# A change to a kernel

A Trainium2 kernel in raw Bass. Each change is traced through the code before it is run; then its result is given, and at the end why.

## The inputs

From the reference program:

~~~python
D_MODEL = 1024
BATCH = 1
SEQ = 256
DEPTH = 1
GRID_W = 64
CTX_LEN = 256
RMS_EPS = 1e-6
SHORT_CONV = 3
D_HYENA = 512
HYENA_ORDER = 2
HYENA_EMB_BANDS = 16
HYENA_EMB_DIM = 1 + 2 * HYENA_EMB_BANDS
HYENA_FILTER_HIDDEN = 64
HYENA_DECAY_TARGET = 1e-2
HYENA_MIN_DECAY = math.log(HYENA_DECAY_TARGET) / 1.5
HYENA_MAX_DECAY = math.log(HYENA_DECAY_TARGET) / 0.3
MLSTM_HEADS = 4
MLSTM_HEAD_DIM = 128
D_MLSTM = MLSTM_HEADS * MLSTM_HEAD_DIM
MLSTM_CHUNK = 128
N_BRANCHES = 2
HY_COLS = (HYENA_ORDER + 1) * D_HYENA
ML_COLS = 4 * D_MLSTM
GATE_COLS = 4 * MLSTM_HEADS
MERGE_COLS = N_BRANCHES * D_MODEL
ML_START = HY_COLS
GATE_START = ML_START + ML_COLS
MERGE_START = GATE_START + GATE_COLS
D_IN_PROJ = MERGE_START + MERGE_COLS
N_EXPERTS = 16
EC_CAPACITY_FACTOR = 2
D_FF_EXPERT = 2 * D_MODEL
DEPTH_2 = 2
HEAD_DIM = 64
ATTN_GROUPS = ((128, 1), (512, 4), (2048, 16))
N_GROUPS = len(ATTN_GROUPS)
HEADS_PER_GROUP = 6
N_ATTN_HEADS = N_GROUPS * HEADS_PER_GROUP
def setup_inputs(seed=0):
    out = dict(first_inputs(seed))
    for name, value in second_inputs(seed + 1).items():
        if name != "x":
            out[name + "_2"] = value
    return out
def setup_inputs(seed=0):
    import zlib
    import numpy as np
    out = dict(_drawn_inputs(seed))
    spreads = {}
    factors = {'b_ada': 3.164,
     'norm_mix_g': 8.0,
     'norm_ffn_g': 38.953,
     'hy_f_b1': 8.0,
     'hy_f_w2': 2.803,
     'hy_f_b2': 7.081,
     'hy_f_w3': 2.897,
     'ml_norm_g': 64.0,
     'rel_bias_2': 8.0,
     'b_in_2': 8.0,
     'ctx': 8.0,
     'c_ctx': 8.0,
     'b_in': 4.856,
     'ml_conv': 8.0,
     'w_branch_ml': 2.889,
     'final_norm_g': 2.704}
    for name, (base, spread) in spreads.items():
        noise = np.random.default_rng([zlib.crc32(name.encode()), seed]).standard_normal(out[name].shape)
        drawn = base * np.exp(spread * noise) if base else spread * noise
        out[name] = __import__('jax').numpy.asarray(drawn.astype(out[name].dtype))
    for name, factor in factors.items():
        out[name] = (out[name] * factor).astype(out[name].dtype)
    return out
~~~

## The kernel

This version passes the check below. Parts that the changes do not touch are left out, as marked.

~~~python
from contextlib import ExitStack
import numpy as np
import concourse.bass as bass
from concourse import mybir
F32 = mybir.dt.float32
F32R = mybir.dt.float32r
ACT = mybir.ActivationFunctionType
ALU = mybir.AluOpType
AX = mybir.AxisListType
P = 128
T = 256
D = 1024
KD = D // P
# ... lines 14 to 25 left out
EXPERTS, CAP, FF = 16, 32, 2048
NFFT = 511
EPS = 1e-6
BIG = 1e4
AH, AD, NG = 18, 64, 3
# ... lines 31 to 36 left out
ALPHA = (2 * DEPTH_2) ** 0.25
LN_EPS = 1e-5
NEG = -1e30
C_ADA, C_NMIX, C_NFFN, C_BIN, C_BMERGE = 0, 48, 56, 64, 92
D_HYC, D_MLC, D_MLG, D_C, D_CC, D_HSKIP = 0, 36, 60, 64, 72, 80
E_QKA, E_QKR, E_GG = 0, 18, 34
# ... lines 43 to 48 stand in the diff
    def add(self, name, n, engines="V"):
        self.first[name] = len(self.engine)
        for i in range(n):
            e = engines[i % len(engines)]
            self.per[e] += 1
            self.engine.append(e)
            self.count.append(self.per[e])
    def add_pairs(self, name, n):
        self.add(name, 2 * n, "V")
        for i in range(n):
            u = self.at(name, 2 * i)
            self.count[u], self.count[u + 1] = self.count[u + 1], self.count[u]
    def freed_before(self, u, v):
        for w in range(u + 1, v):
            if self.engine[w] == self.engine[u]:
                self.count[w] -= 1
        self.count[u] = self.count[v] - 1
    def at(self, name, i=0):
        return self.first[name] + i
def norm_units(units, name, turned, early):
    units.add(name, 3, "V")
    if turned:
        units.add(f"{turned}.0", 2, "V")
    units.add(f"{name}.last", 1, "V")
    units.freed_before(units.at(name, early), units.at(f"{name}.last"))
    if turned:
        units.add(f"{turned}.1", 2, "V")
def layer_units(units, l):
    if l == 0:
        units.add(f"xT{l}.0", 2, "V")
        units.add(f"xT{l}.1", 2, "V")
    units.add(f"va{l}", 6, "V")
# ... lines 81 to 194 left out
def kernel_program(nc, a, k, out):
    U = plan_units()
    with ExitStack() as ctx:
        def sb(name, cols, rows=P):
            return ctx.enter_context(nc.sbuf_tensor(name + "_sb", [rows, cols], F32))
        def sem(name):
            return ctx.enter_context(nc.semaphore(name))
        bank = [ctx.enter_context(nc.psum_tensor(f"bank{i}", [P, 512], F32)) for i in range(8)]
        arena_r = {}
        with ExitStack() as places:
            def part_tensor(name, cols):
                return places.enter_context(nc.sbuf_tensor(name + "_parts", [P, cols], F32R))
# ... lines 207 to 221 left out
        sm = sb("sm", 640)
# ... lines 223 to 237 left out
        x3 = x[:].rearrange("p (t d) -> p t d", t=2)
# ... lines 239 to 287 left out
        fnorm = region(16048, D)
        acc = region(21552, 2, D)
        sgs = region(23616, 2, P)
        sgT = region(23872, T)
# ... lines 292 to 295 left out
        ysb = region(26152, T)
# ... lines 297 to 306 left out
        va = region(4608, 2, AH * AD)
# ... lines 308 to 326 left out
        hTp = tuple(v.rearrange("p k t -> p (k t)").rearrange("p (k s t) -> p k s t", k=KD // 2, s=2)
# ... lines 328 to 470 left out
        halves, half_at, n_part = [], {}, 0
# ... lines 472 to 517 left out
        def halves_by(name, i=0):
            return sum(h[2] <= U.at(name, i) for h in halves)
# ... lines 520 to 526 left out
        def part(n, hi, t=ring_r):
# ... lines 528 to 537 left out
        def wait_emptied(eng, name, n=None):
            last = {}
# ... lines 540 to 550 left out
        def _(sp):
# ... lines 552 to 566 left out
            for n, (parts, last) in enumerate(slots):
                if n >= RING:
                    if n == S_OUT:
                        sp.wait_ge(s["unit_done"], U.at("bc5", 1) + 1)
                        for h in range(2):
                            sp.dma_start(part(N_PRE + h, 0, arena),
                                         by_k(a["w_out"][0])[:, 4 * h:4 * h + 4, 512:D]).then_inc(s["out_landed"], 16)
                    sp.wait_ge(s["unit_done"], slots[n - RING][1] + 1)
                load(n, parts)
                if n == S_ADA[0, 1]:
                    sp.dma_start(win.rearrange("p a b c -> p (a b c)"), k["win"]).then_inc(s["win_landed"], 16)
                    sp.dma_start(x3, a["x"][0].rearrange("(t p) d -> p t d", p=P)).then_inc(s["x_landed"], 16)
# ... lines 579 to 592 left out
            sp.wait_ge(s["unit_done"], U.at("out1.last") + 1)
            for j in (7, 8, 9):
                expert_load(0, j, place_of(j))
            wait_emptied(sp, "out1.last")
# ... lines 597 to 604 left out
            for j in range(11, 2 * PER_EXPERT):
                sp.wait_ge(s["slots_used"], (EXPERTS - 2) * PER_EXPERT + place_of(j) - XRING + 3)
                expert_load(EXPERTS - 2 + j // PER_EXPERT, j % PER_EXPERT, place_of(j))
            for n, (src, _, _, _) in enumerate(halves):
                if n < RING:
                    sp.wait_ge(s["slots_used"], EXPERTS * PER_EXPERT - XRING + len(first_place) + EXPERT_RING[n] + 1)
                elif halves[n - RING][3]:
                    sp.wait_ge(s["slots_used"], EXPERTS * PER_EXPERT + halves[n - RING][3])
# ... lines 613 to 615 left out
                for l in range(DEPTH_2):
                    i = n - half_at["va", l] - RING
                    if n == (RING - 1 if l == 0 else half_at["ff", 0] + RING + 3):
                        if l == 0:
                            sp.wait_ge(s["slots_used"], EXPERTS * PER_EXPERT)
# ... lines 621 to 633 left out
                    if n == half_at["mixo", l] + RING - 1:
                        for dst, w in ((ln1[:, 0], "ln1_g_2"), (ln1[:, 1], "ln1_b_2")):
                            sp.dma_start(dst, spread_row(a[w], l * D, D)).then_inc(s["ln1_landed"], 16)
                    if n == half_at["ff", l] + RING:
                        for dst, w in ((ln2[:, 0], "ln2_g_2"), (ln2[:, 1], "ln2_b_2")):
                            sp.dma_start(dst, spread_row(a[w], l * D, D)).then_inc(s["ln2_landed"], 16)
            for i in range(4):
                t, h = divmod(i, 2)
                sp.wait_ge(s["y_ready"], i + 1)
                sp.dma_start(out[0, t * P:(t + 1) * P, 512 * h:512 * h + 512],
                             x3[:, t, 512 * h:512 * h + 512]).then_inc(s["out_saved"], 16)
# ... lines 645 to 647 left out
        def _(pool):
# ... lines 649 to 680 left out
            for n in range(len(halves)):
                pool.wait_ge(s["hi_ready"], n + 1)
                low, high = half(n, ring_r)
                g.tensor_tensor(low, half(n)[0], high.bitcast(F32), ALU.subtract).then_inc(s["lo_ready"], 1)
        @block.scalar
        def _(act):
            A = nc.scalar
            chain = [0]
            def link(ins):
                chain[0] += 1
                ins.then_inc(s["act_step"], 1)
                act.wait_ge(s["act_step"], chain[0])
            def take(name, i=0):
                u = U.at(name, i)
                assert U.engine[u] == "A", name
                act.wait_ge(s["unit_done"], u + 1)
                return bank[u % 8]
            def give(ins):
                ins.then_inc(s["freed_act"], 1)
            def root(k, dst, src):
                act.wait_ge(s["var_ready"], k)
                A.activation(dst, src, ACT.Sqrt).then_inc(s["sqrt_ready"], 1)
# ... lines 703 to 842 left out
            for h in range(HEADS):
# ... lines 844 to 847 left out
                for t in range(2):
                    b = take(f"inter{h}.{t}")
                    if h:
                        act.wait_ge(s["freed_dve"], U.count[U.at(f"num{h - 1}.{t}")])
# ... lines 852 to 868 left out
            root(2, sm[:, 40:48], sm[:, 32:40])
# ... lines 870 to 886 left out
            root(3, sm[:, 8:10], sm[:, 4:6])
# ... lines 888 to 890 left out
            def expert(e, last=False):
                act.wait_ge(s["slots_used"], e * PER_EXPERT + 4)
                A.activation(sact, bank[0][:], ACT.Silu).then_inc(s["a_read"], 1)
                if last:
                    return
                act.wait_ge(s["slots_used"], e * PER_EXPERT + 12)
                A.copy(ysb, bank[0][:, 0:T]).then_inc(s["y_evac"], 1)
            with act.Fori(0, EXPERTS - 1) as e:
                expert(e)
            expert(EXPERTS - 1, True)
            high_made = [0]
            def high_parts(count):
                for n in range(high_made[0], min(count, len(halves))):
# ... lines 904 to 911 stand in the diff
                return take(name, i)
            def set_aside(name, i, c=None):
                high_parts(halves_by(name, 2 * i + 1) + AHEAD)
                for j in range(2):
                    u, n = U.at(name, 2 * i + j), folds[0]
                    folds[0] += 1
# ... lines 918 to 920 left out
                    A.activation(spare[:, n % 3], bank[u % 8][:, T:2 * T], ACT.Identity,
                                 bias=0.0 if c is None else colC[:, c + j:c + j + 1]).then_inc(s["spared"], 1)
            def take_folded(name, i=0, c=None):
# ... lines 924 to 926 left out
                act.wait_ge(s["folded"], folds[0])
                return bank[u % 8]
            def next_root(n):
                nroot[0] += 1
                root(nroot[0], sm[:, 8:8 + n], sm[:, 0:n])
            def high_x(name, t):
                for i in range(2):
                    u = U.at(f"{name}.{t}", i)
                    act.wait_ge(s["unit_done"], u + 1)
                    A.copy(hTp[i][:, :, 0, t * P:(t + 1) * P],
                           bank[u % 8][:].rearrange("p (k t) -> p k t", k=4)).then_inc(s["x_hi"], 1)
            def norm_root(t):
                nroot[0] += 1
# ... lines 940 to 955 stand in the diff
                    def softmax_exp():
                        act.wait_ge(s["sc_ready"], HPG * l + j + 1)
                        A.activation(sc[:, 0:3], sc[:, 0:3], ACT.Exp, bias=sm[:, 58:59], accum_out=sm[:, 60:61])
                        A.activation(sc[:, 3:9], sc[:, 3:9], ACT.Exp, bias=sm[:, 59:60],
                                     accum_out=sm[:, 61:62]).then_inc(s["exp_done"], 1)
# ... lines 961 to 974 left out
                for i in range(8):
                    b = take_folded(f"gr{l}.{i}", 0, l * P + E_GG + 2 * i)
                    if i >= 2:
                        act.wait_ge(s["freed_dve"], U.count[U.at(f"yrT{l}.{i - 2}")])
                    give(A.activation(gtmp[:, i % 2], b[:], ACT.Silu))
                high_parts(halves_by(f"mixA{l}", 3) + AHEAD)
# ... lines 981 to 987 stand in the diff
                for i in range(2, NF // 2):
                    b = take_folded(f"ffg{l}.{i}")
                    if i < 4:
                        act.wait_ge(s["freed_dve"], U.count[U.at(f"ffun{l}", i - 2)])
                    else:
                        act.wait_ge(s["freed_dve"], U.count[U.at(f"ffu{l}.{i - 2}")])
                    give(A.activation(gtmp[:, i % 2], b[:], ACT.Silu))
                    set_aside(f"ffu{l}.{i}", 0)
                high_parts(halves_by(f"down{l}.last") + AHEAD)
                norm_parts(f"xT{l + 1}" if l < DEPTH_2 - 1 else None)
        @block.vector
        def _(dve):
            V = nc.vector
            chain = [0]
            def link(ins):
                chain[0] += 1
                ins.then_inc(s["dve_step"], 1)
                dve.wait_ge(s["dve_step"], chain[0])
            def take(name, i=0):
                u = U.at(name, i)
                assert U.engine[u] == "V", name
                dve.wait_ge(s["unit_done"], u + 1)
                return bank[u % 8]
            def give(ins):
                ins.then_inc(s["freed_dve"], 1)
            def tt(o, i0, i1, op=ALU.mult):
                return V.tensor_tensor(o, i0, i1, op)
            def stt(o, i0, sc, i1, op0, op1):
                return V.scalar_tensor_tensor(o, i0, sc, i1, op0, op1)
            def inv_root(k, var, rt, inv):
                dve.wait_ge(s["sqrt_ready"], k)
                link(V.reciprocal(inv, rt))
            give(V.tensor_copy(colB[:, 0:80], take("pack_b")[:, 0:80]))
            dve.wait_ge(s["freed_dve"], U.count[U.at("pack_b")])
            dve.sem_inc(s["cols_ready"], 1)
            def sine_arg(b, col, dst, tmp):
# ... lines 1024 to 1026 left out
                link(V.tensor_scalar(tmp, dst, 1 / (2 * np.pi), magic, ALU.mult, ALU.add))
# ... lines 1028 to 1035 left out
            dve.sem_inc(s["freed_dve"], 1)
# ... lines 1037 to 1044 left out
            dve.sem_inc(s["freed_dve"], 1)
            bn = sm[:, 64:64 + 48].rearrange("p (t h c) -> p t h c", t=4, h=2)
# ... lines 1047 to 1084 left out
            dve.wait_ge(s["freed_dve"], U.count[U.at("reltab")])
            dve.sem_inc(s["rel_ready"], 1)
            ada_row(0, 3)
            def ada_columns(batch):
# ... lines 1089 to 1092 left out
                dve.wait_ge(s["freed_dve"], U.count[U.at(f"adacol{batch}", 3)])
# ... lines 1094 to 1124 left out
            tt(hx_pair[1], modulated, hx_pair[0].bitcast(F32), ALU.subtract).then_inc(s["x_split"], 1)
# ... lines 1126 to 1137 left out
            def conv(k, dst, wc, stride, rows, last_unit):
                dve.wait_ge(s["freed_act"], U.count[last_unit])
# ... lines 1140 to 1167 left out
            tt(hc_pair[1], modulated, hc_pair[0].bitcast(F32), ALU.subtract).then_inc(s["c_split"], 1)
            gate_weights = w_gate[:].rearrange("p (k c) -> p k c", k=KD)
            link(V.tensor_copy(wg_pair[0], gate_weights))
            tt(wg_pair[1], gate_weights, wg_pair[0].bitcast(F32), ALU.subtract).then_inc(s["wg_split"], 1)
# ... lines 1172 to 1184 left out
            dve.sem_inc(s["freed_dve"], 1)
# ... lines 1186 to 1194 left out
            dve.wait_ge(s["freed_dve"], U.count[U.at("crow", 1)])
# ... lines 1196 to 1203 left out
            dve.wait_ge(s["freed_dve"], U.count[U.at("xrow", 1)])
# ... lines 1205 to 1214 left out
            dve.sem_inc(s["freed_dve"], 1)
# ... lines 1216 to 1225 left out
            for first, sums in ((0, folded_z), (4, folded_x)):
# ... lines 1227 to 1229 left out
                tt(late, late, early, ALU.subtract).then_inc(s["z_folded"], 1)
# ... lines 1231 to 1241 left out
            dve.sem_inc(s["freed_dve"], 1)
            def w_distance(h):
# ... lines 1244 to 1257 left out
                dve.sem_inc(s["freed_dve"], 1)
            for h in range(HEADS):
# ... lines 1260 to 1266 left out
                for t in range(2):
                    b = take(f"num{h}.{t}")
                    dve.wait_ge(s["freed_act"], U.count[U.at(f"inter{h}.{t}")])
                    give(tt(NUM[:, t, h], b[:, 0:258].rearrange("p (d c) -> p d c", d=2), tmpB[:, t], ALU.add))
            def spectrum(o):
# ... lines 1272 to 1275 left out
                if o:
                    wait_emptied(dve, "hT")
                    link(V.tensor_copy(yb_pair[0], YB))
                    tt(yb_pair[1], YB, yb_pair[0].bitcast(F32), ALU.subtract).then_inc(s["yb_split"], 1)
                    dve.wait_ge(s["unit_done"], U.at("yo0", 1) + 1)
                for f in range(2):
# ... lines 1282 to 1289 left out
                    dve.wait_ge(s["freed_dve"], U.count[U.at(f"uf{o}", 2 * f + 1)])
                dve.sem_inc(s["y_spec"], 1)
            spectrum(0)
            dve.wait_ge(s["freed_dve"], U.count[U.at("num3.1")])
# ... lines 1294 to 1313 left out
            for i in range(2):
# ... lines 1315 to 1322 left out
                dve.wait_ge(s["freed_dve"], U.count[U.at("yo0", i)])
# ... lines 1324 to 1337 left out
            for i in range(2):
                b = take("yo1", i)[:].rearrange("p (c s t) -> p c s t", c=2, s=2)
                c = slice(2 * i, 2 * i + 2)
# ... lines 1341 to 1348 left out
                link(tt(b[:, :, 1], b[:, :, 1], terms[:, :, 1], ALU.subtract))
                V.tensor_copy(high[:, :, P:T], b[:, :, 0])
                link(V.tensor_copy(high[:, :, P - 1::-1], b[:, :, 1]))
                tt(low[:, :, P:T], b[:, :, 0], high[:, :, P:T].bitcast(F32), ALU.subtract)
                tt(low[:, :, P - 1::-1], b[:, :, 1], high[:, :, P - 1::-1].bitcast(F32), ALU.subtract).then_inc(s["z_split"], 1)
                dve.wait_ge(s["z_split"], i + 1)
                dve.sem_inc(s["freed_dve"], 1)
            for c in range(2, 4):
                gated_branch(c)
            for c in range(4):
# ... lines 1359 to 1363 left out
                tt(low, b, high.bitcast(F32), ALU.subtract).then_inc(s["merged_ready"], 1)
                dve.wait_ge(s["merged_ready"], c + 1)
                dve.sem_inc(s["freed_dve"], 1)
# ... lines 1367 to 1371 left out
            for i in range(4):
                n, t = divmod(i, 2)
                u = U.at("out1", i) if i < 3 else U.at("out1.last")
                b = take("out1", i) if i < 3 else take("out1.last")
                dve.wait_ge(s["freed_dve"], U.count[u] - 1)
                link(tt(mtmp[:, 2], b[:], bc2[:, 512 * n:512 * n + 512]))
                v = x3[:, t, 512 * n:512 * n + 512]
                give(tt(v, v, mtmp[:, 2], ALU.add))
# ... lines 1380 to 1395 stand in the diff
            link(ins)
            dve.sem_inc(s["freed_dve"], 1)
            link(V.tensor_reduce(sm[:, 24:26], affn, AX.X, ALU.max))
            link(tt(affn, affn, sm[:, 24:26].unsqueeze(2).broadcast_to([P, 2, 16]), ALU.subtract))
            dve.sem_inc(s["soft_arg"], 1)
            dve.wait_ge(s["aff_exp"], 1)
# ... lines 1402 to 1406 left out
            dve.wait_ge(s["freed_dve"], U.count[U.at("affT")])
            def select(e):
                tt(aff1, affT, ident[0:16, bass.ds(e, 1)].broadcast_to([16, T])).then_inc(s["row_masked"], 1)
                dve.wait_ge(s["row_spread"], e + 1)
                row = bank[3][:, T:2 * T]
                for t in range(2):
                    own = affn[:, t, bass.ds(e, 1)]
                    V.tensor_scalar(rjunk[0][:, t], row, own, 0.0, ALU.is_gt, ALU.add, accum_out=rank[:, 0, t:t + 1])
                    ins = V.scalar_tensor_tensor(rjunk[1][:, t], row, own, ltmask[:, t], ALU.is_equal, ALU.mult,
# ... lines 1416 to 1420 left out
                for t in range(2):
                    ins = V.tensor_scalar(sel[:, t], iota, rank[:, 0, t:t + 1], sm[:, 12 + t:13 + t], ALU.is_equal, ALU.mult)
                ins.then_inc(s["sel_ready"], 1)
            def gathered_tokens(e):
                dve.wait_ge(s["gathered"], e + 1)
                got = bank[1][:, 0:T].rearrange("p (d c) -> p d c", d=KD)
# ... lines 1427 to 1429 left out
            def gated_selection(e):
                dve.wait_ge(s["sel_ready"], e + 1)
                for t in range(2):
                    ins = V.tensor_scalar(sgs[:, t].rearrange("p (g c) -> p g c", g=4),
                                          iota.unsqueeze(1).broadcast_to([P, 4, CAP]),
                                          rank[:, 0, t:t + 1], affn[:, t, bass.ds(e, 1)], ALU.is_equal, ALU.mult)
# ... lines 1436 to 1440 left out
            V.memset(acc, 0.0).then_inc(s["acc_done"], 1)
            def expert(e, last=False):
                if not last:
# ... lines 1444 to 1446 left out
                tt(hact, bank[1][:], sact).then_inc(s["hact"], 1)
                dve.wait_ge(s["sg_turned"], e + 1)
                V.tensor_copy(sgT, bank[3][:, 0:T]).then_inc(s["sgT_evac"], 1)
                if not last:
                    gated_selection(e + 1)
                dve.wait_ge(s["hT_turned"], e + 1)
                V.tensor_copy(hTs.rearrange("p c t -> p (c t)"), bank[2][:]).then_inc(s["hT_evac"], 1)
                if not last:
                    gathered_tokens(e + 1)
                if last:
                    dve.wait_ge(s["acc_done"], EXPERTS)
                    wait_emptied(dve, "bc5")
                    for t in range(2):
                        link(tt(acc[:, t], acc[:, t], bc5))
                        link(tt(x3[:, t], x3[:, t], acc[:, t], ALU.add))
                    for g in range(4):
                        rows_ = slice(32 * g, 32 * g + 32)
                        ins = V.tensor_copy(gate_rows[rows_], bc5[rows_, g * T:(g + 1) * T])
                    link(ins)
                    dve.wait_ge(s["slots_used"], EXPERTS * PER_EXPERT)
                    tt(ysb, bank[0][:, 0:T], gate_rows).then_inc(s["y_evac"], 1)
                dve.wait_ge(s["scat_done"], e + 1)
                dve.wait_ge(s["acc_done"], e + 1)
                if last:
                    return
                for n in range(4):
                    o = acc[:, :, n * T:(n + 1) * T]
                    ins = tt(o, bank[4 + n][:].rearrange("p (t d) -> p t d", t=2), o, ALU.add)
                ins.then_inc(s["acc_done"], 1)
# ... lines 1476 to 1501 stand in the diff
                    c, t = order[i]
                    b = held[c, t] = take(name, i) if i < 3 else take(f"{name}.last")
                    link(stt(b[:], x3[:, t, 512 * c:512 * c + 512], ALPHA, b[:], ALU.mult, ALU.add))
                    return V.bn_stats(bn[:, t, c], b[:])
                def normed(t, ins):
                    nonlocal signalled
                    link(ins)
                    link(V.bn_aggr(sm[:, 24 + 2 * t:26 + 2 * t], bn[:, t].rearrange("p h c -> p (h c)")))
                    dve.sem_inc(s["var_ready"], 1)
                    nroot[0] += 1
                    if t == 0:
                        dve.wait_ge(landed_sem, landed_count)
                    for c in range(2):
                        b = held[c, t][:]
                        ins = stt(b, b, sm[:, 24 + 2 * t:25 + 2 * t], w[:, 0, 512 * c:512 * c + 512], ALU.subtract, ALU.mult)
                    link(ins)
                    inv_root(nroot[0], sm[:, 25 + 2 * t:26 + 2 * t], sm[:, 8 + t:9 + t], sm[:, 16 + t:17 + t])
                    for c in range(2):
                        ins = stt(x3[:, t, 512 * c:512 * c + 512], held[c, t][:], sm[:, 16 + t:17 + t],
                                  w[:, 1, 512 * c:512 * c + 512], ALU.mult, ALU.add)
# ... lines 1522 to 1524 left out
                        dve.sem_inc(s["freed_dve"], 1)
# ... lines 1526 to 1530 left out
                if early == 2:
                    summed(2)
                if turned:
                    low_x(turned, 0, n0)
                normed(1, summed(3))
                if turned:
# ... lines 1537 to 1548 stand in the diff
            def fold(name, i, outs=None):
                b = bank[U.at(name, 2 * i) % 8]
                for j in range(2):
                    n, v = folds[0], bank[U.at(name, 2 * i + j) % 8]
                    folds[0] += 1
                    dve.wait_ge(s["spared"], n + 1)
                    dst = outs[:, j] if outs is not None else b[:, j * T:(j + 1) * T]
                    tt(dst, v[:, 0:T], spare[:, n % 3], ALU.add).then_inc(s["folded"], 1)
                dve.wait_ge(s["folded"], folds[0])
                return b
            def fold_first(name, i):
                b = fold(name, i)
                dve.sem_inc(s["freed_dve"], 1)
# ... lines 1562 to 1569 stand in the diff
                    for t in range(2):
                        b = take(f"va{l}", 2 * i + t)
                        give(tt(va[:, t, 512 * i:512 * i + wd], b[:, 0:wd], vbias_a[:, 512 * i:512 * i + wd], ALU.add))
                for i in range(9):
                    fold(f"qka{l}", i, qka[:, 2 * i:2 * i + 2])
                    dve.sem_inc(s["freed_dve"], 2)
                def attention_out(j):
                    b = take(f"attn{l}.{j}")
                    for t in range(2):
                        ins = V.tensor_scalar(ya[:, t, j * AD:(j + 1) * AD], b[:, t * AD:(t + 1) * AD], sm[:, 62 + t:63 + t], None, ALU.mult)
                    give(ins)
                relg = relB.rearrange("p (g j) t -> p g j t", g=NG)
                for j in range(HPG):
# ... lines 1583 to 1585 left out
                    else:
                        dve.wait_ge(s["freed_dve"], U.count[U.at(f"va{l}", 5)])
# ... lines 1588 to 1590 left out
                    give(stt(sc[:, 0:3], b0[:, 0:384].rearrange("p (g t) -> p g t", g=3), scale, relg[:, :, j, P:T], ALU.mult, ALU.add))
                    give(stt(c1[:, 0:2], b1[:].rearrange("p (g t) -> p g t", g=2), scale, relg[:, 0:2, j], ALU.mult, ALU.add))
                    give(stt(c1[:, 2], b2[:, 0:T], scale, relg[:, 2, j], ALU.mult, ALU.add))
                    dve.wait_ge(s["freed_dve"], U.count[U.at(f"score{l}.{j}", 2)])
                    V.tensor_reduce(sm[:, 56:57], sc[:, 0:3], AX.XY, ALU.max)
                    link(V.tensor_reduce(sm[:, 57:58], sc[:, 3:9], AX.XY, ALU.max))
                    link(V.tensor_scalar(sm[:, 58:60], sm[:, 56:58], -1.0, None, ALU.mult))
# ... lines 1598 to 1618 left out
                    if j:
                        dve.wait_ge(s["freed_dve"], U.count[U.at(f"attn{l}.{j - 1}")])
# ... lines 1621 to 1632 left out
                for h in range(RH):
                    for t in range(2):
                        dve.wait_ge(s["freed_act"], U.count[U.at(f"ro{l}.{h}", t)])
# ... lines 1636 to 1643 left out
                for n in range(8):
                    fold(f"gate{l}", n)
                    dve.sem_inc(s["freed_dve"], 1)
# ... lines 1647 to 1653 left out
                for c in range(8):
                    fold(f"gr{l}.{c}", 0)
                    dve.sem_inc(s["freed_dve"], 1)
                    dve.wait_ge(s["freed_act"], U.count[U.at(f"gr{l}.{c}")])
# ... lines 1658 to 1660 left out
                    hi, lo = (ybTp[c // 4][:, 2 * (c % 4):2 * (c % 4) + 2, s_] for s_ in range(2))
# ... lines 1662 to 1675 left out
                if l == 0:
                    dve.wait_ge(s["x_done"], 4)
                layer_norm(f"mixo{l}", ((0, 0), (0, 1), (1, 0), (1, 1)), ln1, s["ln1_landed"], 32 * (l + 1),
                           s["x_done"], 8 * l + 4, f"x2T{l}", 8 * l + 4)
                for t in range(2):
                    b = take(f"ffun{l}", t)
                    dve.wait_ge(s["freed_act"], U.count[U.at(f"ffgn{l}", t)])
                    give(tt(hn[:, t], b[:], gtmp[:, t]))
                for i in range(2, NF // 2):
                    fold(f"ffg{l}.{i}", 0)
                    dve.sem_inc(s["freed_dve"], 1)
# ... lines 1687 to 1690 left out
                    dve.wait_ge(s["freed_act"], U.count[U.at(f"ffg{l}.{i}")])
# ... lines 1692 to 1698 left out
        def _(pe):
            M = nc.tensor
            def open_unit(name, i=0):
                u = U.at(name, i)
                if u >= 8:
                    v = u - 8
                    pe.wait_ge(freed[U.engine[v]], U.count[v])
# ... lines 1706 to 1708 left out
            def mm(o, l, r, first=True, last=True):
                return M.matmul(o, l, r, start=first, stop=last)
            def tr(o, i):
                return M.transpose(o, i, ident[:])
            def gemm_T(name, i, w, cols, xT, nk=KD, turned=None):
                b = open_unit(name, i)
                for j, c in enumerate(cols):
                    for q in range(nk):
                        if turned and i + j == 0 and q % 2 == 0:
                            wait_emptied(pe, turned, q // 2 + 1)
# ... lines 1719 to 1735 left out
            def split_N(name, i, n0, pair, t, made=None, between=None):
                b = open_unit(name, i)
                c = slice(t * P, (t + 1) * P)
                for q in range(KD):
                    if q == 4 and between is not None:
                        between()
                    if q % 4 == 0:
                        pe.wait_ge(s["pre_hi"], split_slots.index(n0 + q // 4) + 1)
# ... lines 1744 to 1748 left out
                for q in range(KD):
                    if q % 4 == 0:
                        pe.wait_ge(s["pre_lo"], split_slots.index(n0 + q // 4) + 1)
                    ins = mm(b[:], pair[0][:, q, c], part(n0 + q // 4, 0)[:, q % 4], False, q == KD - 1)
                close(ins)
            def turn(name, src3, n=4, ready=None, count=0):
                for i in range(n):
                    if ready and i % 2 == 0:
                        pe.wait_ge(ready, count + i // 2 + 1)
# ... lines 1758 to 2000 left out
            def turn_out(t):
                wait_emptied(pe, "out1" if t == 0 else "out1.last", 3 if t == 0 else 1)
# ... lines 2003 to 2035 left out
            def spread_gates(e):
                pe.wait_ge(s["row_masked"], e + 1)
                mm(bank[3][:, T:2 * T], ones[0:16], aff1).then_inc(s["row_spread"], 1)
# ... lines 2039 to 2046 left out
            def expert(e, pair, second, last=False):
# ... lines 2048 to 2061 left out
                for c in range(8):
                    w = slot_of(c, 2)
                    o = bank[c // 4]
# ... lines 2065 to 2069 left out
                    if c == 3 and not last:
                        spread_gates(e + 1)
                pe.wait_ge(s["sg_copied"], e + 1)
                if not last:
                    pe.wait_ge(s["sel_ready"], e + 2)
                for t in range(2):
                    ins = tr(bank[3][:, t * P:(t + 1) * P], sgs[:, t])
                ins.then_inc(s["sg_turned"], 1)
                pe.wait_ge(s["hact"], e + 1)
                for c in range(4):
                    ins = tr(bank[2][:, c * P:(c + 1) * P], hact[:, c:512:4])
                ins.then_inc(s["hT_turned"], 1)
                if not last:
                    gather(e + 1)
                pe.wait_ge(s["hT_evac"], e + 1)
                for r in range(4):
                    w = slot_of(8 + r, 4)
                    for c in range(4):
                        for g in range(4):
                            ins = mm(bank[0][32 * g:32 * g + 32, 0:T], hTs[:, c, 32 * r:32 * r + 32], w[c][:, T * g:T * (g + 1)],
                                     r + c == 0, r + c == 6)
                    ins.then_inc(s["slots_used"], 1)
                pe.wait_ge(s["y_evac"], e + 1)
                pe.wait_ge(s["sgT_evac"], e + 1)
# ... lines 2094 to 2100 stand in the diff
            expert(0, None, 0)
            expert(1, None, 1)
            with pe.Fori(2, EXPERTS - 2, 2) as e:
                expert(e, e, 0)
                expert(e + 1, e, 1)
            expert(EXPERTS - 2, EXPERTS - 2, 0)
            expert(EXPERTS - 1, EXPERTS - 2, 1, True)
# ... lines 2108 to 2111 left out
            def mm3(o, lhs, rhs, first, last):
                mm(o, lhs[0], rhs[0], first, False)
                mm(o, lhs[0], rhs[1], False, False)
                return mm(o, lhs[1], rhs[0], False, last)
            def both(pair, *at):
                return tuple(v[at] for v in pair)
            def tokens(q, t):
                v = hTp[q // 4][:, q % 4, :, t * P:(t + 1) * P]
# ... lines 2120 to 2130 left out
            def unit_wide(name, i, n):
                for j in range(2):
                    wide_T(name, 2 * i + j, n, j * P, hTp, KD)
            def cols_T(o, n, c, xT, nk):
                w = weights(n)
                for q in range(nk):
                    ins = mm3(o, both(w, slice(None), q, slice(c, c + P)), both(xT, slice(None), q), q == 0, q == nk - 1)
                return ins
            def unit_T(name, i, n, xT, nk=KD, c0=0):
                b = open_unit(name, i)
                for j in range(2):
                    ins = cols_T(b[:, j * T:(j + 1) * T], n, c0 + j * P, xT, nk)
                close(ins)
            def turn_x(name, t, count):
                for i in range(2):
                    pe.wait_ge(s["x_done"], count + 2 * t + i + 1)
                    b = open_unit(f"{name}.{t}", i)
                    for j in range(4):
# ... lines 2149 to 2159 stand in the diff
                            w = weights(n + q // 4)
                        ins = mm3(b[:], tokens(q, t), both(w, slice(None), q % 4), q == 0, q == KD - 1)
                        if t == 1 and q == 3:
                            ins.then_inc(s["slots_used"], 1)
                    close(ins)
            def chunk_N(name, i0, n, width, xT, made=None):
# ... lines 2166 to 2168 left out
                for h in range(steps):
# ... lines 2170 to 2172 left out
                    for t in range(2):
                        for q in range(nk):
                            kt_ = h * nk + q
                            x_ = tokens(kt_, t) if xT is hTp else both(xT, slice(None), kt_, slice(t * P, (t + 1) * P))
                            ins = mm3(banks[t][:, 0:width], x_,
                                      both(w, slice(None), q, slice(0, width)), kt_ == 0, kt_ == KD - 1)
                        if h == steps - 1:
                            close(ins)
                    if h < steps - 1:
                        ins.then_inc(s["slots_used"], 1)
# ... lines 2183 to 2190 stand in the diff
                    unit_wide(f"qka{l}", i, half_at["qka", l] + i)
                wait_emptied(pe, f"qka{l}")
                def attention(j):
                    wait_emptied(pe, f"pT{l}.{j}")
                    if j == 0:
                        wait_emptied(pe, f"va{l}")
                    b = open_unit(f"attn{l}.{j}")
                    for t in range(2):
                        terms = [(g, kt_) for g in range(NG) for kt_ in range(t + 1)]
                        for n, (g, kt_) in enumerate(terms):
                            c = (HPG * g + j) * AD
                            blk = g if t == 0 else 3 + 2 * g + kt_
                            ins = mm(b[:, t * AD:(t + 1) * AD], pT[:, blk], va[:, kt_, c:c + AD], n == 0, n == len(terms) - 1)
                    close(ins)
                for j in range(HPG):
# ... lines 2206 to 2223 left out
                    for i in range(QKR_AT[j]):
                        unit_wide(f"qkr{l}.{j}", i, half_at["qkr", l, j] + i)
                    for i in range(VR_AT[j]):
                        chunk_N(f"vr{l}.{j}", 2 * i, half_at["vr", l, j] + 2 * i, 512, hTp)
# ... lines 2228 to 2328 left out
def constants():
# ... lines 2330 to 2343 left out
    tt = np.linspace(0.0, 1.0, T, dtype=f)[:, None]
# ... lines 2345 to 2347 left out
    lo, hi = np.log(1e-2) / 1.5, np.log(1e-2) / 0.3
# ... lines 2349 to 2423 left out
~~~

## The check

Each version is built for the chip and then run in the instruction-level simulator with its race detector on. The run must end, and the outputs must be finite and agree with the reference within bounds. A version can fail by a data race, a semaphore race, a deadlock, NaN or inf, wrong values, a read of memory that it has not written, or a refusal by the build. The simulator fills memory that was never written with NaN and refuses most reads of bytes that still belong to an earlier tile.

## Change 1, to the kernel above

~~~diff
--- before.py
+++ after.py
@@ -43,6 +43,7 @@
 QKR_AT = (3, 3, 2, 0, 0, 0)
 VR_AT = (0, 0, 0, 2, 1, 1)
 AHEAD = 2
+LAST_BANKS = ((0, 1, 4, 5), (2, 3, 6, 7))
 class Units:
     def __init__(self):
         self.first, self.engine, self.count, self.per = {}, [], [], {"A": 0, "V": 0}
@@ -904,8 +905,9 @@
                     act.wait_ge(half_landed[n % RING], 16 * (n // RING + 1))
                     A.copy(half(n, ring_r)[1], half(n)[0]).then_inc(s["hi_ready"], 1)
                 high_made[0] = max(high_made[0], count)
-            root(4, sm[:, 8:10], sm[:, 4:6])
-            nroot = [4]
+            high_parts(1)
+            root(4, sm[:, 8:9], sm[:, 4:5])
+            nroot = [5]
             folds = [0]
             def take2(name, i=0):
                 high_parts(halves_by(name, i) + AHEAD)
@@ -940,16 +942,19 @@
                 act.wait_ge(s["var_ready"], nroot[0])
                 A.activation(sm[:, 8 + t:9 + t], sm[:, 25 + 2 * t:26 + 2 * t], ACT.Sqrt,
                              bias=cst[:, 2:3]).then_inc(s["sqrt_ready"], 1)
-            def norm_parts(name):
+            def norm_parts(name, count=0):
                 for t in range(2):
                     norm_root(t)
+                    if t == 1:
+                        high_parts(count)
                     if name:
                         high_x(name, t)
             high_parts(AHEAD)
             for l in range(DEPTH_2):
                 if l == 0:
-                    for t in range(2):
-                        high_x(f"xT{l}", t)
+                    high_x("xT0", 0)
+                    root(5, sm[:, 9:10], sm[:, 5:6])
+                    high_x("xT0", 1)
                 for i in range(9):
                     set_aside(f"qka{l}", i, l * P + E_QKA + 2 * i)
                 for j in range(HPG):
@@ -981,7 +986,7 @@
                 for i in range(4):
                     set_aside(f"mixB{l}", i)
                 high_parts(halves_by(f"mixo{l}.last") + AHEAD)
-                norm_parts(f"x2T{l}")
+                norm_parts(f"x2T{l}", halves_by(f"mixo{l}.last") + AHEAD + 1)
                 for t in range(2):
                     b = take2(f"ffgn{l}", t)
                     give(A.activation(gtmp[:, t], b[:], ACT.Silu))
@@ -1380,16 +1385,17 @@
                 dve.wait_ge(s["freed_dve"], U.count[u])
                 ins = V.bn_stats(bn[:, t, n], v)
             link(ins)
-            def rms(kroot, stats):
-                for t in range(2):
+            def mean_squares(tiles, stats):
+                for t in tiles:
                     link(V.bn_aggr(sm[:, 16 + 2 * t:18 + 2 * t], stats[:, t].rearrange("p h c -> p (h c)")))
-                m2 = sm[:, 16:20].rearrange("p (t c) -> p t c", c=2)
-                link(tt(sm[:, 4:6], m2[:, :, 0], m2[:, :, 0]))
-                link(tt(sm[:, 4:6], sm[:, 4:6], m2[:, :, 1], ALU.add))
-                link(V.tensor_scalar(sm[:, 4:6], sm[:, 4:6], EPS, None, ALU.add))
+                m2 = sm[:, 16:20].rearrange("p (t c) -> p t c", c=2)[:, tiles[0]:tiles[-1] + 1]
+                v = sm[:, 4 + tiles[0]:5 + tiles[-1]]
+                link(tt(v, m2[:, :, 0], m2[:, :, 0]))
+                link(tt(v, v, m2[:, :, 1], ALU.add))
+                link(V.tensor_scalar(v, v, EPS, None, ALU.add))
                 dve.sem_inc(s["var_ready"], 1)
-                inv_root(kroot, sm[:, 4:6], sm[:, 8:10], sm[:, 12:14])
-            rms(3, bn)
+            mean_squares((0, 1), bn)
+            inv_root(3, sm[:, 4:6], sm[:, 8:10], sm[:, 12:14])
             b = take("route")
             for t in range(2):
                 ins = stt(affn[:, t], b[:, t * 16:(t + 1) * 16], sm[:, 12 + t:13 + t], shift_row, ALU.mult, ALU.add)
@@ -1476,26 +1482,40 @@
             with dve.Fori(0, EXPERTS - 1) as e:
                 expert(e)
             expert(EXPERTS - 1, True)
-            result = [bank[4 + n][:].rearrange("p (t d) -> p t d", t=2) for n in range(4)]
+            def low_x(name, t, n0):
+                for i in range(2):
+                    b = take(f"{name}.{t}", i)[:].rearrange("p (k t) -> p k t", k=4)
+                    dve.wait_ge(s["x_hi"], n0 + i + 1)
+                    hi, lo = (hTp[i][:, :, s_, t * P:(t + 1) * P] for s_ in range(2))
+                    give(tt(lo, b, hi.bitcast(F32), ALU.subtract))
+            result = [[bank[n][:, 0:T] for n in LAST_BANKS[t]] for t in range(2)]
             quarter = [slice(n * T, (n + 1) * T) for n in range(4)]
             quarter_bn = sm[:, 64:64 + 48].rearrange("p (t h c) -> p t h c", t=2, h=4)
-            for n in range(4):
-                ins = tt(result[n], result[n], x3[:, :, quarter[n]], ALU.add)
-            link(ins)
-            for t in range(2):
+            def summed_tile(t):
                 for n in range(4):
-                    ins = V.bn_stats(quarter_bn[:, t, n], result[n][:, t])
-            link(ins)
-            rms(4, quarter_bn)
-            for t in range(2):
+                    ins = tt(result[t][n], result[t][n], x3[:, t, quarter[n]], ALU.add)
+                link(ins)
+            def normed_tile(t):
                 for n in range(4):
-                    ins = stt(x3[:, t, quarter[n]], result[n][:, t], sm[:, 12 + t:13 + t], fnorm[:, quarter[n]], ALU.mult, ALU.mult)
+                    ins = V.bn_stats(quarter_bn[:, t, n], result[t][n])
+                link(ins)
+                mean_squares((t,), quarter_bn)
+            def scaled_tile(t):
+                inv_root(4 + t, sm[:, 4 + t:5 + t], sm[:, 8 + t:9 + t], sm[:, 12 + t:13 + t])
+                for n in range(4):
+                    ins = stt(x3[:, t, quarter[n]], result[t][n], sm[:, 12 + t:13 + t], fnorm[:, quarter[n]], ALU.mult, ALU.mult)
                     if n % 2:
                         ins.then_inc(s["x_done"], 1)
+            summed_tile(0)
+            normed_tile(0)
+            scaled_tile(0)
+            dve.sem_inc(s["freed_dve"], 2)
+            summed_tile(1)
+            low_x("xT0", 0, 0)
+            normed_tile(1)
+            scaled_tile(1)
             dve.wait_ge(s["x_done"], 4)
-            dve.sem_inc(s["acc_done"], 1)
-            dve.sem_inc(s["freed_dve"], 2)
-            nroot, folds = [4], [0]
+            nroot, folds = [5], [0]
             def layer_norm(name, order, w, landed_sem, landed_count, signal, signalled, turned=None, n0=0):
                 held = {}
                 def summed(i):
@@ -1537,12 +1557,6 @@
                     low_x(turned, 1, n0 + 2)
             def flat(v, i):
                 return v[:, 2 * i:2 * i + 2].rearrange("p k t -> p (k t)")
-            def low_x(name, t, n0):
-                for i in range(2):
-                    b = take(f"{name}.{t}", i)[:].rearrange("p (k t) -> p k t", k=4)
-                    dve.wait_ge(s["x_hi"], n0 + i + 1)
-                    hi, lo = (hTp[i][:, :, s_, t * P:(t + 1) * P] for s_ in range(2))
-                    give(tt(lo, b, hi.bitcast(F32), ALU.subtract))
             def split(pair, i, b):
                 link(V.tensor_copy(flat(pair[0], i), b[:]))
                 give(tt(flat(pair[1], i), b[:], flat(pair[0], i).bitcast(F32), ALU.subtract))
@@ -1562,8 +1576,7 @@
                 return b
             for l in range(DEPTH_2):
                 if l == 0:
-                    for t in range(2):
-                        low_x(f"xT{l}", t, 2 * t)
+                    low_x("xT0", 1, 2)
                 dve.wait_ge(s["vb_landed"], 16 * (l + 1))
                 for i in range(3):
                     wd = 512 if i < 2 else 128
@@ -2094,7 +2107,8 @@
                 pe.wait_ge(s["acc_done"], e + 1)
                 for t in range(2):
                     for g in range(4):
-                        ins = mm(bank[4 + g][:, t * T:(t + 1) * T], sgT[32 * g:32 * g + 32, t * P:(t + 1) * P], ysb[32 * g:32 * g + 32])
+                        o = bank[LAST_BANKS[t][g]][:, 0:T] if last else bank[4 + g][:, t * T:(t + 1) * T]
+                        ins = mm(o, sgT[32 * g:32 * g + 32, t * P:(t + 1) * P], ysb[32 * g:32 * g + 32])
                         if last and (t, g) in ((0, 3), (1, 2)):
                             ins.then_inc(s["unit_done"], 1)
                 ins.then_inc(s["scat_done"], 1)
@@ -2149,11 +2163,11 @@
                         d = 4 * i + j
                         ins = tr(b[:, j * P:(j + 1) * P], x3[:, t, d * P:(d + 1) * P])
                     close(ins)
-            def first_chunk_N(name, n, turned, count):
+            def first_chunk_N(name, n, turned, count, turn_at=5):
                 for t in range(2):
                     b = open_unit(name, t)
                     for q in range(KD):
-                        if t == 0 and q == 5:
+                        if t == 0 and q == turn_at:
                             turn_x(turned, 1, count)
                         if q % 4 == 0:
                             wait_emptied(pe, f"{turned}.{t}", q // 4 + 1)
@@ -2183,8 +2197,7 @@
             for l in range(DEPTH_2):
                 if l == 0:
                     turn_x(f"xT{l}", 0, 0)
-                    pe.wait_ge(s["acc_done"], EXPERTS + 1)
-                first_chunk_N(f"va{l}", half_at["va", l], f"xT{l}", 8 * l)
+                first_chunk_N(f"va{l}", half_at["va", l], f"xT{l}", 8 * l, 5 if l else 7)
                 for i in range(1, 3):
                     chunk_N(f"va{l}", 2 * i, half_at["va", l] + 2 * i, 512 if i < 2 else 128, hTp)
                 for i in range(9):
~~~

### Trace

1. Hunks in order.
 - `LAST_BANKS` constant, two tuples of four PSUM banks.
 - ACT: `high_parts(1)` before root 4, which now covers `sm[:, 8:9]`; `nroot = [5]`.
 - ACT `norm_parts` gains `count` and calls `high_parts(count)` before the second `high_x`.
 - ACT, l = 0: `high_x` tile 0, root 5 on `sm[:, 9:10]`, `high_x` tile 1.
 - ACT, `x2T{l}`: count is `halves_by(mixo.last) + AHEAD + 1`.
 - DVE: `rms` becomes `mean_squares(tiles, stats)`, with `inv_root` outside.
 - DVE: the final norm is split per token tile; `low_x` moves up; `freed_dve` += 2 comes earlier; the 17th `acc_done` is gone.
 - DVE: the old `low_x` is removed, and layer 0 keeps only `low_x("xT0", 1, 2)`.
 - PE: the last scatter goes to `LAST_BANKS[t][g]`, columns 0:T.
 - PE: `turn_at` is 7 for layer 0, and the `acc_done` wait is removed.

2. Last scatter. t = 0 writes banks 0, 1, 4, 5; t = 1 writes 2, 3, 6, 7. Does anything still read banks 0 to 3? Bank 0 is read by ACT Silu (`sact`) and by DVE `tt(ysb, bank[0]...)`; bank 1 by `tt(hact, bank[1][:], sact)`; bank 2 by the `hTs` copy; bank 3 by the `sgT` copy. PE has waited on `hact`, `hT_evac`, `y_evac` and `sgT_evac` at e+1. The Silu precedes `hact` because it raises `a_read`, which DVE waits for at e+1 before `hact`. Banks 4 to 7 were drained by expert 14, and `acc_done` is then 1 + 15 = 16 = e+1. Closed by those waits.

3. Accumulate bits. Each of the eight matmuls uses the default start and stop. The Trainium skill's PSUM page states that a first matmul clears bits for the whole bank over its quadrants and overwrites. Each bank now has one group. The row tiles g = 0..3 also land in distinct banks, so the page's warning about two row tiles in one bank does not apply. DVE waits `scat_done` 16, which the last matmul raises, and matmuls complete in order.

4. `mean_squares` shapes. For (0,): `bn_aggr` into 16:18, m2 is [P,1,2], v is `sm[:, 4:5]`. For (1,): 18:20, m2 slice 1:2, v is `sm[:, 5:6]`. For (0,1): 4:6, as before, and `inv_root(3, ...)` follows. `quarter_bn` is 2·4·6 = 48 columns: 64:88 for tile 0, 88:112 for tile 1. In `summed_tile` only one input is PSUM. Closed.

5. Root counts. `var_ready` reaches 4 after `normed_tile(0)` and 5 after `normed_tile(1)`. ACT `root(4)` and `root(5)` wait those numbers and raise `sqrt_ready`, which DVE awaits as 4 + t. Both sides then start from 5, and the next root uses 6 on both. `sm[:, 9:10]`, written by root 5, is not read in `scaled_tile(0)`, which reads 8:9. Closed.

6. Which banks are the next units? The unit plan is partly left out. xT0.0 takes two units, xT0.1 two, va0 six, so banks are b, b+1 / b+2, b+3 / b+4 onward. In the earlier code PE turned tile 0 once `x_done` was 1 or 2, while tile 1 still sat in banks 4 to 7, and waited `acc_done` 17 only before va0. That fits b = 0: xT0.0 in 0, 1; xT0.1 in 2, 3; va0.0 in 4; va0.1 in 5; va0.2 and va0.3 in 6, 7. `LAST_BANKS` matches this layout.

7. Is the removed `acc_done` wait covered?
 - xT0.0 unit 0 writes bank 0 after `x_done` 1, raised by the n = 1 instruction of tile 0, which follows the last read of bank 0 in DVE order.
 - Unit 1 writes bank 1 after `x_done` 2.
 - va0.0 (bank 4) opens after the whole of `turn_x("xT0", 0, 0)`, so after `x_done` 2, raised by n = 3, the reader of bank 5. Bank 4 was read by n = 2.
 - xT0.1 unit 0 writes bank 2 after `x_done` 3, raised on n = 1 of tile 1 (bank 3). Unit 1 writes bank 3 after 4.
 - va0.1 (bank 5) opens later still.
 - va0.2 and va0.3 (banks 6, 7) open after `first_chunk_N`, which holds the `x_done` 4 wait.
 The skill calls the VectorE queue strict FIFO, so n = 1's increment covers n = 0.

8. The early `dve.sem_inc(s["freed_dve"], 2)`. It is a sequencer increment with no wait, so it can fire while the tile 0 multiplies run and before tile 1 is touched. Could it free bank 6 or 7 too early? Units that rely on it in banks 0, 1, 4, 5 also sit behind `x_done` 1 or 2; those in 6, 7 sit behind `x_done` 4 as in step 7. It precedes the `give`s of xT0.0 in DVE order, as before, so the running count is unchanged. Closed by `pe.wait_ge(s["x_done"], count + 2 * t + i + 1)`.

9. Is there a cycle at layer 0? DVE scales tile 0 (`x_done` 2), sums tile 1, then waits in `low_x` for xT0.0 and `x_hi` 1, 2. PE turns tile 0 from `x_done` alone. ACT runs `high_parts(AHEAD)`, then `high_x("xT0", 0)`, needing only PE's turns, then waits `var_ready` 5. DVE's `low_x` completes, `normed_tile(1)` raises 5, root 5 is made, tile 1 is scaled, `x_done` is 4. PE meanwhile runs q = 0..6 of va0.0, needing xT0.0 emptied (given by the early `low_x`) and halves 0 and 1 (both made before `high_x`), and at q = 7 waits `x_done` 3 and 4. No cycle.

10. Tile 0 data. PE reads `x3[:, 0]` while DVE reads and writes `x3[:, 1]`: disjoint. ACT writes the high part of `hTp` for tile 0, DVE the low part; `low_x` waits `x_hi` before reading the same bank. Can the earlier low writes hit `fnorm` before `scaled_tile(1)` reads it? The high writes could already run during tile 1's scaling in the passing order, and high and low interleave every 256 columns, so a region of 1024 columns inside `hTp` would already have been hit. No sign of overlap. PE has finished reading `sgT` and `ysb` by `scat_done`.

11. `high_parts(1)` now precedes root 4. Half 0 is loaded after `slots_used` passes `EXPERTS * PER_EXPERT - XRING + len(first_place) + EXPERT_RING[0] + 1`, which needs only expert slots, none of which waits on ACT after its last Silu. So no hang. Could the high copy's destination still hold expert weights or `sact`? Earlier it ran after all scatters; now only `half_landed` orders it. The layout of `half` and `EXPERT_RING` is left out. The `slots_used` wait before the load exists to free that ring place, but whether it covers the high half is not shown. This stays a possible, unestablished hazard.

12. `norm_parts` with count H + 3, H being the halves in use up to mixo.last. The last index is H + 2, whose load needs half H + 2 - RING consumed. PE has finished mixo by the time norm root 1 runs, so every index below H is consumed when RING is at least 3, and AHEAD = 2 suggests that much. The later `take2("ffgn")` needs these halves anyway. No cycle appears.

13. Names. `low_x` is defined before its first use and before `layer_norm`. `LAST_BANKS` is at module level. No printed line still waits for `acc_done` 17, though lines left out on SP cannot be searched.

14. Weighing. The riskiest new access is the reuse of banks 2, 3, 6, 7 without the whole-norm wait, closed by the `x_done` 3 and 4 waits in `turn_x`. The remaining doubt is where the first high half lies (step 11), with a race as its form. Nothing printed establishes a failure, so the forecast is a pass.

Verdict before the run: it passes the check (chance of passing: 77 in 100).

### Result

The version passed the check. It also gave the right result on a Trainium2 chip.

## Why change 1 passed

A near version failed with a data race:

~~~text
PsumBankConflict: PSUM bank conflict (core 0): PE WRITE(bank6) and the earlier PE WRITE(bank6) both use PSUM bank 6, partitions 0-31, and nothing orders them: the earlier instruction is PE instruction #4347 and engine PE is only synchronized with PE instructions through #4345. PSUM collision: two Tensor Engine matmuls from different row tiles (stationary operands at SBUF partitions 32 and 0, tiling mode 32x128) write the same PSUM bank quadrant (partitions 0-127 and 0-127) without ordering. The PE array runs different row tiles of one tiling mode concurrently; on trn2 this is NRT error 1004 (PSUM_COLLISION) at 4 or more fp32 columns per matmul and silently wrong sums at 1-2 columns.
[cut]
~~~

From that version to this one (the hunks that bear on the fault; 2 others are left out):

~~~diff
--- before.py
+++ after.py
@@ -44,4 +44,5 @@
 VR_AT = (0, 0, 0, 2, 1, 1)
 AHEAD = 2
+LAST_BANKS = ((0, 1, 4, 5), (2, 3, 6, 7))
 class Units:
     def __init__(self):
@@ -1488,20 +1489,22 @@
                     hi, lo = (hTp[i][:, :, s_, t * P:(t + 1) * P] for s_ in range(2))
                     give(tt(lo, b, hi.bitcast(F32), ALU.subtract))
-            result = [[bank[4 + 2 * t + c][:] for c in range(2)] for t in range(2)]
-            columns_of = (slice(0, 512), slice(512, D))
+            result = [[bank[n][:, 0:T] for n in LAST_BANKS[t]] for t in range(2)]
+            quarter = [slice(n * T, (n + 1) * T) for n in range(4)]
+            quarter_bn = sm[:, 64:64 + 48].rearrange("p (t h c) -> p t h c", t=2, h=4)
             def summed_tile(t):
-                for c in range(2):
-                    ins = tt(result[t][c], result[t][c], x3[:, t, columns_of[c]], ALU.add)
+                for n in range(4):
+                    ins = tt(result[t][n], result[t][n], x3[:, t, quarter[n]], ALU.add)
                 link(ins)
             def normed_tile(t):
-                for c in range(2):
-                    ins = V.bn_stats(bn[:, t, c], result[t][c])
+                for n in range(4):
+                    ins = V.bn_stats(quarter_bn[:, t, n], result[t][n])
                 link(ins)
-                mean_squares((t,))
+                mean_squares((t,), quarter_bn)
             def scaled_tile(t):
                 inv_root(4 + t, sm[:, 4 + t:5 + t], sm[:, 8 + t:9 + t], sm[:, 12 + t:13 + t])
-                for c in range(2):
-                    stt(x3[:, t, columns_of[c]], result[t][c], sm[:, 12 + t:13 + t], fnorm[:, columns_of[c]],
-                        ALU.mult, ALU.mult).then_inc(s["x_done"], 1)
+                for n in range(4):
+                    ins = stt(x3[:, t, quarter[n]], result[t][n], sm[:, 12 + t:13 + t], fnorm[:, quarter[n]], ALU.mult, ALU.mult)
+                    if n % 2:
+                        ins.then_inc(s["x_done"], 1)
             summed_tile(0)
             normed_tile(0)
@@ -2103,10 +2106,9 @@
                 pe.wait_ge(s["sgT_evac"], e + 1)
                 pe.wait_ge(s["acc_done"], e + 1)
-                for n in range(2):
+                for t in range(2):
                     for g in range(4):
-                        t = (g + n) % 2 if last else n
-                        o = bank[4 + 2 * t + g // 2][:, (g % 2) * T:(g % 2 + 1) * T] if last else bank[4 + g][:, t * T:(t + 1) * T]
+                        o = bank[LAST_BANKS[t][g]][:, 0:T] if last else bank[4 + g][:, t * T:(t + 1) * T]
                         ins = mm(o, sgT[32 * g:32 * g + 32, t * P:(t + 1) * P], ysb[32 * g:32 * g + 32])
-                        if last and (n, g) in ((0, 3), (1, 2)):
+                        if last and (t, g) in ((0, 3), (1, 2)):
                             ins.then_inc(s["unit_done"], 1)
                 ins.then_inc(s["scat_done"], 1)
~~~

It could most easily have broken in the last scatter. There four row tiles, with stationary operands `sgT[32 * g:32 * g + 32, ...]`, each write PSUM once per token tile.

The rule, from the message and the skill's PSUM page: two TensorE writes from different row tiles of one tiling mode must not use one bank and quadrant unordered.

The near version used `bank[4 + 2 * t + g // 2]` with `t = (g + n) % 2`. Its second matmul (n = 0, g = 1, operand at partition 32) wrote bank 6, columns T:2T. Its fifth (n = 1, g = 0, operand at partition 0) wrote bank 6, columns 0:T. That fits the message's bank 6 and partitions 32 and 0, and it is the first such pair in issue order. Separate columns do not help.

Here `bank[LAST_BANKS[t][g]][:, 0:T]` gives the eight matmuls eight different banks. Before the change, `bank[4 + g]` gave each row tile its own bank.

Earlier contents of banks 0 to 3 are drained by the PE waits on `hact`, `hT_evac`, `sgT_evac` and `y_evac`, and of banks 4 to 7 by `acc_done` at 16.

The removed `acc_done` wait at 17 is replaced by the `x_done` waits in `turn_x`: 1 and 2 for tile 0, 3 and 4 for tile 1.

The trace in hindsight. Steps 2 and 3 decided it: drained banks, and row tiles in distinct banks. Step 3 names the very hazard the near version met. Step 7 covers the removed wait: bank 5's last read raises `x_done` 2, bank 7's raises 4.

Step 6 infers the bank offset from a unit plan partly left out. Step 10 partly leans on the earlier ordering for `fnorm`, step 12 on a guess that RING is at least 3, and step 11 leaves the place of the first high half open.

The simulator's pass settles these doubts for its race detector and deadlock checks. The chip's right result shows that run came out right, not that every schedule would.

To carry over. When row-tiled matmuls are given new PSUM destinations, list bank and row tile for each one in issue order. Unordered writes from different row tiles of one tiling mode must not share a bank and quadrant, even in separate columns.
